# Reciprocal square root helper for all RMS norms: ScalarE square root seed with one Newton step in place of the integer seed with three steps

A Trainium2 kernel in Tile, reviewed for correctness before it was run.

## The reference

~~~python
import jax
import jax.numpy as jnp
from jax import lax
import numpy as np
D_MODEL = 2048
BATCH = 1
SEQ = 256
DEPTH = 2
MLSTM_HEADS = 4
MLSTM_V_DIM = D_MODEL // (2 * MLSTM_HEADS)
MLSTM_QK_DIM = MLSTM_V_DIM // 2
MLSTM_CHUNK = 64
CONV_WIDTH = 4
HEAD_DIM = 64
ATTN_HEADS = D_MODEL // (2 * HEAD_DIM)
KV_HEADS = 4
WINDOW = 128
ATTN_BLOCK = WINDOW
D_FF = 4 * D_MODEL
NORM_EPS = 1e-6
N_MOD = 6
MLSTM_QK_W = MLSTM_HEADS * MLSTM_QK_DIM
MLSTM_V_W = MLSTM_HEADS * MLSTM_V_DIM
ATTN_Q_W = ATTN_HEADS * HEAD_DIM
ATTN_KV_W = KV_HEADS * HEAD_DIM
D_MIX = MLSTM_V_W + ATTN_Q_W
IN_SIZES = (MLSTM_QK_W, MLSTM_QK_W, MLSTM_V_W, MLSTM_V_W, MLSTM_HEADS, MLSTM_HEADS, ATTN_Q_W, ATTN_KV_W, ATTN_KV_W)
D_IN = sum(IN_SIZES)
kernel_name = 'hymba_mlstm_swa_sink_alibi_sandwich_adaln'
def rms_norm(x, g):
    xf = x.astype(jnp.float32)
    y = xf * lax.rsqrt(jnp.mean(xf * xf, axis=-1, keepdims=True) + NORM_EPS)
    return (y * g.astype(jnp.float32)).astype(x.dtype)
def causal_depthwise_conv(x, w, b):
    y = lax.conv_general_dilated(
        x, w[:, None, :].astype(x.dtype), window_strides=(1,),
        padding=((CONV_WIDTH - 1, 0),), dimension_numbers=('NWC', 'WIO', 'NWC'),
        feature_group_count=x.shape[-1])
    return y + b.astype(x.dtype)
def mlstm_chunkwise(q, k, v, i_pre, f_pre):
    B, S, H, Dk = q.shape
    Dv = v.shape[-1]
    L = MLSTM_CHUNK
    NC = S // L
    q = q.reshape(B, NC, L, H, Dk) * (Dk ** -0.5)
    k = k.reshape(B, NC, L, H, Dk)
    v = v.reshape(B, NC, L, H, Dv)
    ig = i_pre.reshape(B, NC, L, H)
    b = jnp.cumsum(jax.nn.log_sigmoid(f_pre).reshape(B, NC, L, H), axis=2)
    b_end = b[:, :, -1]
    a = b_end[:, :, None] - b + ig
    m_loc = jnp.max(a, axis=2)
    kw = k * jnp.exp(a - m_loc[:, :, None])[..., None]
    C_loc = jnp.einsum('bclhk,bclhv->bchkv', kw, v)
    n_loc = jnp.sum(kw, axis=2)
    def step(carry, inp):
        C, n, m = carry
        be, ml, Cl, nl = inp
        m_new = jnp.maximum(be + m, ml)
        s_prev = jnp.exp(be + m - m_new)
        s_loc = jnp.exp(ml - m_new)
        C_new = s_prev[..., None, None] * C + s_loc[..., None, None] * Cl
        n_new = s_prev[..., None] * n + s_loc[..., None] * nl
        return (C_new, n_new, m_new), (C, n, m)
    init = (jnp.zeros((B, H, Dk, Dv), q.dtype), jnp.zeros((B, H, Dk), q.dtype), jnp.zeros((B, H), q.dtype))
    xs = tuple(jnp.moveaxis(t, 1, 0) for t in (b_end, m_loc, C_loc, n_loc))
    _, (C_prev, n_prev, m_prev) = lax.scan(step, init, xs)
    C_prev = jnp.moveaxis(C_prev, 0, 1)
    n_prev = jnp.moveaxis(n_prev, 0, 1)
    m_prev = jnp.moveaxis(m_prev, 0, 1)
    causal = jnp.tril(jnp.ones((L, L), dtype=bool))
    Dlog = b[:, :, :, None, :] - b[:, :, None, :, :] + ig[:, :, None, :, :]
    Dlog = jnp.where(causal[None, None, :, :, None], Dlog, -jnp.inf)
    inter = b + m_prev[:, :, None, :]
    m_t = jnp.maximum(inter, jnp.max(Dlog, axis=3))
    Pqk = jnp.exp(Dlog - m_t[:, :, :, None, :]) * jnp.einsum('bcthd,bcshd->bctsh', q, k)
    s_inter = jnp.exp(inter - m_t)
    num = (jnp.einsum('bctsh,bcshv->bcthv', Pqk, v)
           + s_inter[..., None] * jnp.einsum('bcthd,bchdv->bcthv', q, C_prev))
    den = jnp.sum(Pqk, axis=3) + s_inter * jnp.einsum('bcthd,bchd->bcth', q, n_prev)
    h = num / jnp.maximum(jnp.abs(den), jnp.exp(-m_t))[..., None]
    return h.reshape(B, S, H, Dv)
def sliding_window_sink_attention(q, k, v, sinks):
    B, S, Hq, Dh = q.shape
    Hkv = k.shape[2]
    G = Hq // Hkv
    T = ATTN_BLOCK
    NB = S // T
    f32 = jnp.float32
    qb = q.astype(f32).reshape(B, NB, T, Hkv, G, Dh) * (Dh ** -0.5)
    def banded(t):
        tb = t.astype(f32).reshape(B, NB, T, Hkv, Dh)
        prev = jnp.pad(tb, ((0, 0), (1, 0), (0, 0), (0, 0), (0, 0)))[:, :-1]
        return jnp.concatenate([prev, tb], axis=2)
    kb, vb = banded(k), banded(v)
    scores = jnp.einsum('bnqhgd,bnkhd->bnhgqk', qb, kb)
    r = jnp.arange(T)[:, None]
    u = jnp.arange(2 * T)[None, :]
    dist = r + T - u
    key_pos = jnp.arange(NB)[:, None] * T + jnp.arange(2 * T)[None, :] - T
    valid = ((dist >= 0) & (dist < WINDOW))[None] & (key_pos >= 0)[:, None, :]
    slopes = jnp.exp2(-8.0 * (jnp.arange(Hq, dtype=f32) + 1.0) / Hq).reshape(Hkv, G)
    alibi = -slopes[:, :, None, None] * dist.astype(f32)
    scores = jnp.where(valid[None, :, None, None], scores + alibi[None, None], -jnp.inf)
    sink = sinks.astype(f32).reshape(Hkv, G)[None, None, :, :, None, None]
    m = jnp.maximum(jnp.max(scores, axis=-1, keepdims=True), sink)
    p = jnp.exp(scores - m)
    probs = p / (jnp.sum(p, axis=-1, keepdims=True) + jnp.exp(sink - m))
    out = jnp.einsum('bnhgqk,bnkhd->bnqhgd', probs, vb)
    return out.reshape(B, S, Hq, Dh)
def token_mixer(h, w_in, conv_w, conv_b, b_i, b_f, g_mlstm_head, g_attn_out, attn_sinks, w_out):
    B, S, _ = h.shape
    f32 = jnp.float32
    proj = h @ w_in
    offs = [int(o) for o in np.cumsum(IN_SIZES)[:-1]]
    q_m, k_m, v_m, o_m, i_pre, f_pre, q_a, k_a, v_a = jnp.split(proj, offs, axis=-1)
    qk = jax.nn.silu(causal_depthwise_conv(jnp.concatenate([q_m, k_m], axis=-1), conv_w, conv_b))
    q_m, k_m = jnp.split(qk, 2, axis=-1)
    hm = mlstm_chunkwise(
        q_m.reshape(B, S, MLSTM_HEADS, MLSTM_QK_DIM).astype(f32),
        k_m.reshape(B, S, MLSTM_HEADS, MLSTM_QK_DIM).astype(f32),
        v_m.reshape(B, S, MLSTM_HEADS, MLSTM_V_DIM).astype(f32),
        (i_pre + b_i).astype(f32), (f_pre + b_f).astype(f32))
    hm = rms_norm(hm, g_mlstm_head) * jax.nn.sigmoid(o_m.reshape(B, S, MLSTM_HEADS, MLSTM_V_DIM).astype(f32))
    hm = hm.reshape(B, S, MLSTM_V_W).astype(h.dtype)
    ha = sliding_window_sink_attention(
        q_a.reshape(B, S, ATTN_HEADS, HEAD_DIM),
        k_a.reshape(B, S, KV_HEADS, HEAD_DIM),
        v_a.reshape(B, S, KV_HEADS, HEAD_DIM), attn_sinks)
    ha = rms_norm(ha.reshape(B, S, ATTN_Q_W), g_attn_out).astype(h.dtype)
    return jnp.concatenate([hm, ha], axis=-1) @ w_out
def squared_relu_mlp(h, w_up, w_down):
    return jnp.square(jax.nn.relu(h @ w_up)) @ w_down
def setup_inputs(seed: int = 0) -> dict:
    key = jax.random.key(seed)
    ks = jax.random.split(key, 24)
    nrm = jax.random.normal
    L = DEPTH
    def gain(k, shape):
        return 1.0 + 0.05 * nrm(k, shape, jnp.float32)
    return {
        'x': nrm(ks[0], (BATCH, SEQ, D_MODEL), jnp.float32),
        'c': nrm(ks[1], (BATCH, D_MODEL), jnp.float32),
        'w_ada': 0.5 * D_MODEL ** -0.5 * nrm(ks[2], (L, D_MODEL, N_MOD * D_MODEL), jnp.float32),
        'b_ada': 0.02 * nrm(ks[3], (L, N_MOD * D_MODEL), jnp.float32),
        'g_pre_mix': gain(ks[4], (L, D_MODEL)),
        'g_post_mix': gain(ks[5], (L, D_MODEL)),
        'g_pre_mlp': gain(ks[6], (L, D_MODEL)),
        'g_post_mlp': gain(ks[7], (L, D_MODEL)),
        'w_in': D_MODEL ** -0.5 * nrm(ks[8], (L, D_MODEL, D_IN), jnp.float32),
        'conv_w': CONV_WIDTH ** -0.5 * nrm(ks[9], (L, CONV_WIDTH, 2 * MLSTM_QK_W), jnp.float32),
        'conv_b': 0.02 * nrm(ks[10], (L, 2 * MLSTM_QK_W), jnp.float32),
        'b_i': 0.1 * nrm(ks[11], (L, MLSTM_HEADS), jnp.float32),
        'b_f': jnp.linspace(3.0, 6.0, MLSTM_HEADS, dtype=jnp.float32)[None, :] + 0.1 * nrm(ks[12], (L, MLSTM_HEADS), jnp.float32),
        'g_mlstm_head': gain(ks[13], (L, MLSTM_HEADS, MLSTM_V_DIM)),
        'g_attn_out': gain(ks[14], (L, ATTN_Q_W)),
        'attn_sinks': 0.5 * nrm(ks[15], (L, ATTN_HEADS), jnp.float32),
        'w_out': D_MIX ** -0.5 * nrm(ks[16], (L, D_MIX, D_MODEL), jnp.float32),
        'w_up': D_MODEL ** -0.5 * nrm(ks[17], (L, D_MODEL, D_FF), jnp.float32),
        'w_down': D_FF ** -0.5 * nrm(ks[18], (L, D_FF, D_MODEL), jnp.float32),
    }
def reference(x, c, w_ada, b_ada, g_pre_mix, g_post_mix, g_pre_mlp, g_post_mlp, w_in, conv_w, conv_b,
              b_i, b_f, g_mlstm_head, g_attn_out, attn_sinks, w_out, w_up, w_down):
    c_act = jax.nn.silu(c)
    for l in range(DEPTH):
        mod = c_act @ w_ada[l] + b_ada[l]
        shift_a, scale_a, gate_a, shift_m, scale_m, gate_m = [m[:, None, :] for m in jnp.split(mod, N_MOD, axis=-1)]
        h = rms_norm(x, g_pre_mix[l]) * (1.0 + scale_a) + shift_a
        y = token_mixer(h, w_in[l], conv_w[l], conv_b[l], b_i[l], b_f[l], g_mlstm_head[l],
                        g_attn_out[l], attn_sinks[l], w_out[l])
        x = x + gate_a * rms_norm(y, g_post_mix[l])
        h = rms_norm(x, g_pre_mlp[l]) * (1.0 + scale_m) + shift_m
        y = squared_relu_mlp(h, w_up[l], w_down[l])
        x = x + gate_m * rms_norm(y, g_post_mlp[l])
    return x
_drawn_inputs = setup_inputs
def setup_inputs(seed=0):
    import zlib
    import numpy as np
    out = dict(_drawn_inputs(seed))
    spreads = {}
    factors = {'g_post_mlp': 2.854,
     'conv_b': 8.0,
     'b_i': 64.0,
     'g_mlstm_head': 21.615,
     'g_attn_out': 11.638,
     'g_post_mix': 2.751,
     'attn_sinks': 3.57}
    for name, (base, spread) in spreads.items():
        noise = np.random.default_rng([zlib.crc32(name.encode()), seed]).standard_normal(out[name].shape)
        drawn = base * np.exp(spread * noise) if base else spread * noise
        out[name] = jnp.asarray(drawn.astype(out[name].dtype))
    for name, factor in factors.items():
        out[name] = (out[name] * factor).astype(out[name].dtype)
    return out
~~~

## The kernel before

This version passed the check below.

Parts that the change does not touch are left out, as marked.

~~~python
from contextlib import ExitStack, nullcontext
import concourse.bass as bass
import concourse.tile as tile
from concourse import mybir
from concourse._compat import with_exitstack
F32 = mybir.dt.float32
F32R = mybir.dt.float32r
BF16 = mybir.dt.bfloat16
I32 = mybir.dt.int32
AF = mybir.ActivationFunctionType
ALU = mybir.AluOpType
AX = mybir.AxisListType
PSUM = bass.MemoryType.PSUM
P = 128
D = 2048
KT = D // P
S = 256
DEPTH = 2
EPS = 1e-6
NH = 4
DK = 128
DV = 256
BIG = 1e30
NL = 234
O_GPM, O_GPL, O_CW, O_CB, O_GM, O_GA, O_SK, O_BI = 0, 16, 32, 64, 72, 80, 88, 104
O_BA, O_GQM, O_GQL = 106, 202, 218
NCOL = DEPTH * NL
K_ID, K_DIST, K_CAUS = 0, 128, 512
NCONST = 640
@with_exitstack
def hymba_kernel(ctx: ExitStack, tc: tile.TileContext, x_d, c_d, cols_d, cons_d, wada_d,
                 wst_d, wsu_d, win_d, wg_d, wout_d, wup_d, wdn_d, out_d):
    nc = tc.nc
    V, A, T, G = nc.vector, nc.scalar, nc.tensor, nc.gpsimd
    def pool(name, bufs=1, **kw):
        return ctx.enter_context(tc.tile_pool(name=name, bufs=bufs, **kw))
    cp = pool("const")
    xp = pool("xres")
    rawp = pool("raw", bufs=6)
    hip = pool("whi", bufs=4)
    lop = pool("wlo", bufs=4)
    htp = pool("ht", bufs=4)
    yp = pool("y", bufs=8)
    gpp = pool("gp", bufs=1)
    colp = pool("modcols", bufs=1)
    smp = pool("small", bufs=4)
    jkp = pool("junk", bufs=1)
    drp = pool("gates", bufs=2, space=bass.MemoryType.DRAM)
    ps_mm = pool("ps_mm", bufs=4, space=PSUM)
    ps_x = pool("ps_x", bufs=4, space=PSUM)
    x = xp.tile([P, 2, D], F32, name="x")
    cols = cp.tile([P, NCOL], F32, name="cols")
    cons = cp.tile([P, NCONST], F32, name="cons")
    cact = cp.tile([P, D], F32, name="cact")
    zrow = cp.tile([4, P], F32, name="zrow")
    orow = cp.tile([4, P], F32, name="orow")
    ident = cons[:, K_ID:K_ID + P]
    dist = cons[:, K_DIST:K_DIST + 384]
    caus = cons[:, K_CAUS:K_CAUS + P]
    G.memset(zrow, 0.0)
    G.memset(orow, 1.0)
    YW = 2 * (DV + 1)
    CH = [slice(c * 512, (c + 1) * 512) for c in range(4)]
    TK = [slice(0, P), slice(P, S)]
    def ytile(name):
        return yp.tile([P, YW], F32, tag="y", name=name)[:, 0:512]
    def both_parts(name):
        return htp.tile([P, 4, 2, S], F32R, tag="ht", name=name)
    def square_sum(src, acc, name, **kw):
        jk = jkp.tile([P, 512], BF16, tag="jk", name=name)
        return A.activation(jk[:, :src.shape[-1]], src, AF.Square, accum_out=acc, **kw).ins
    def lcol(l, off, n):
        base = l * NL + off
        return cols[:, base:base + n]
    hold = {"hi": None, "lo": None, "ada": None}
    def rsqrt(ssq, n_over, n, name):
        v, y, t = [smp.tile([P, n], F32, tag=f"rs_{a}", name=f"{name}_{a}") for a in "vyt"]
        V.tensor_scalar(v, ssq, 1.0 / n_over, EPS, ALU.mult, ALU.add)
        V.tensor_scalar(y.bitcast(I32), v.bitcast(I32), -0.5, 1597463007.0, ALU.mult, ALU.add)
        V.tensor_scalar(v, v, -0.5, None, ALU.mult)
        for _ in range(3):
            if n == 1:
                V.tensor_scalar(t, y, y, v, ALU.mult, ALU.mult)
            else:
                V.tensor_tensor(t, y, y, ALU.mult)
                V.tensor_tensor(t, t, v, ALU.mult)
            last = V.scalar_tensor_tensor(y, t, 1.5, y, ALU.add, ALU.mult)
        hold["ada"] = last.ins
        return y
    SHA, SCA, GTA, SHM, SCM, GTM = range(6)
    plan = []
    def halves(kind, l, u, src):
        return [("w", [((kind, l, u), 8 * i)], src[i]) for i in range(2)]
    def ada_items(l, vs, j0=0, j1=KT // 2):
        return [("a", l, v, jp) for jp in range(j0, j1) for v in vs]
    def weave(ws, *segments):
        at = {}
        for ads, start, upto in segments:
            for k, a in enumerate(ads):
                at.setdefault(start + int(k * (upto - start) / len(ads)), []).append(a)
        for n, w in enumerate(ws):
            plan.append(w)
            plan.extend(at.pop(n, []))
        assert not at
    UV0, UKV, UQ0, UQ1, UQM, UKM, UV1, UO0, UO1 = range(9)
    FIRST = (UV0, UKV, UQ0, UQ1)
    NUP = (4, 2)
    LAST = (0, 1, 2, 3)
    for l in range(DEPTH):
        ins = [halves("in", l, u, win_d[l, u]) for u in range(9)]
        if l:
            mix_w = [ins[UV0][0], ins[UKV][0], ins[UV0][1], ins[UKV][1]] + sum(ins[2:], [])
        else:
            mix_w = sum((ins[u] for u in range(9) if u not in FIRST), [])
        mix_w += [h for c in range(4) for h in halves("out", l, c, wout_d[l, c])]
        ups = [halves("up", l, u, wup_d[l, u]) for u in range(16)]
        dns = [[("w", [(("dn", l, (e, c)), 0)], wdn_d[l, e, c]) for c in range(4)] for e in range(8)]
        mlp_w = []
        for e in range(8):
            mlp_w += sum(ups[max(2 * e + 2, NUP[l]):2 * e + 3], []) + dns[e] + sum(ups[max(2 * e + 3, NUP[l]):2 * e + 4], [])
        n0 = len(mix_w)
        if l == 0:
            for e in range(8):
                plan += ada_items(l, (SCA, SHA), e, e + 1)
                plan.append(("w", [(("in", l, u), 2 * e) for u in FIRST], wst_d[e]))
            ada = ada_items(0, (SCM, SHM))
            weave(mix_w, (ada_items(0, (GTA,)), 0, 8), (ada[:10], 8, n0 - 2))
            plan += [ups[u][0] for u in range(4)]
            for e, (a0, a1) in zip(range(4, 8), ((10, 11), (11, 12), (12, 14), (14, 16))):
                plan += ada[a0:a1]
                plan.append(("w", [(("up", l, u), 2 * e) for u in LAST], wsu_d[e - 4]))
            weave(mlp_w, (ada_items(0, (GTM,)) + ada_items(1, (SCA, SHA)) + ada_items(1, (SCM,)), 2, 50))
        else:
            weave(mix_w, (ada_items(1, (GTA,)), 3, 12), (ada_items(1, (SHM,)), 12, n0 - 3))
            weave([ups[u][h] for h in range(2) for u in range(2)] + mlp_w, (ada_items(1, (GTM,)), 4, 40))
    loads, subs, ada_fifo = [], [], []
    for it in plan:
        for h in range(2):
            if it[0] == "a":
                _, l, v, jp = it
                ada_fifo.append((len(loads), l, v, 2 * jp + h))
                loads.append(wada_d[l, v, 2 * jp + h])
            else:
                nb = len(it[1])
                blocks = [(it[1][0][0], it[1][0][1] + 4 * h)] if nb == 1 else it[1][nb // 2 * h:nb // 2 * (h + 1)]
                w = 4 // len(blocks)
                for i, (unit, kt) in enumerate(blocks):
                    subs += [(len(loads), unit, kt + k, w * i + k) for k in range(0, w, 2)]
                loads.append(it[2][h])
    LA, RING, AHEAD = 2, 4, 5
    raws, splits = {}, {}
    st = {"load": 0, "split": 0, "mm": 0}
    modc = [colp.tile([P, 6, KT], F32, name=f"modc{l}") for l in range(DEPTH)]
    modn = {}
    def load_to(n):
        while st["load"] <= min(n, len(loads) - 1):
            k = st["load"]
            raw = rawp.tile([P, 2048], F32, tag="raw", name=f"raw{k}")
            nc.sync.dma_start(raw, loads[k])
            raws[k] = raw
            st["load"] += 1
    def behind(what):
        return tc.issue_after(hold[what]) if hold[what] is not None else nullcontext()
    def ada_op():
        k, l, v, j = ada_fifo.pop(0)
        load_to(k + AHEAD)
        w = raws[k]
        with behind("ada"):
            V.scalar_tensor_tensor(w, w, 1.0, cact, ALU.mult, ALU.mult, accum_out=modc[l][:, v, j:j + 1])
        n = modn[l, v] = modn.get((l, v), 0) + 1
        gate = v in (GTA, GTM)
        if n % (KT if gate else 2):
            return
        j0 = 0 if gate else n - 2
        m = modc[l][:, v, j0:n]
        V.tensor_tensor(m, m, lcol(l, O_BA + 16 * v + j0, n - j0), ALU.add)
        if v in (SCA, SCM):
            g = lcol(l, (O_GPM if v == SCA else O_GPL) + j0, n - j0)
            V.scalar_tensor_tensor(m, m, 1.0, g, ALU.add, ALU.mult)
        if gate:
            V.tensor_tensor(m, m, lcol(l, O_GQM if v == GTA else O_GQL, KT), ALU.mult)
    def ada_until(l, *vs, n=KT):
        while any(modn.get((l, v), 0) < n for v in vs):
            ada_op()
    def split():
        s = st["split"]
        n, unit, kt, k0 = subs[s]
        while ada_fifo and ada_fifo[0][0] < n - 3:
            ada_op()
        load_to(n + AHEAD)
        raw = raws[n][:, k0 * 512:(k0 + 2) * 512].rearrange("p (a b) -> p a b", a=2)
        hi = hip.tile([P, 2, 512], F32R, tag="whi", name=f"whi{s}")
        lo = lop.tile([P, 2, 512], F32R, tag="wlo", name=f"wlo{s}")
        with behind("hi"):
            A.activation(hi, raw, AF.Copy)
        if ada_fifo and ada_fifo[0][0] < n:
            ada_op()
        with behind("lo"):
            V.tensor_tensor(lo, raw, hi.bitcast(F32), ALU.subtract)
        splits[s] = (unit, kt, hi, lo)
        st["split"] += 1
    def prefill(n=LA):
        while st["split"] < min(st["mm"] + n, len(subs)):
            split()
    def take():
        s = st["mm"]
        st["mm"] += 1
        return splits.pop(s)
    class Task:
        def __init__(self, gen):
            self.gen, self.done = gen, False
            tasks.append(self)
        def advance(self):
            try:
                next(self.gen)
            except StopIteration:
                self.done = True
                tasks.remove(self)
        def finish(self):
            n = 0
            while not self.done:
                n += 1
                assert n < 500
                self.advance()
                if n > 3:
                    side()
    tasks = []
    live = {"x": 0, "w": 0, "t": 0, "q": 0}
    def side():
        for t in list(tasks):
            if not t.done:
                t.advance()
    def xalloc(name):
        live["x"] += 1
        assert live["x"] <= 4, name
        return ps_x.tile([P, 512], F32, tag="x", name=name)
    def xdone(n=1):
        live["x"] -= n
    class Unit:
        def __init__(self, name, unit, nk, act, body, spare=False, banks=2):
            self.unit, self.nk, self.act, self.body, self.spare = unit, nk, act, body, spare
            self.started = [False] * banks
            if spare:
                self.ps = [xalloc(f"{name}_{b}") for b in range(banks)]
            else:
                self.ps = [ps_mm.tile([P, 512], F32, tag="mm", name=f"{name}_{b}") for b in range(banks)]
        def mm(self, slab, **kw):
            unit, kt0, hi, lo = slab
            assert unit == self.unit, (unit, self.unit)
            for k in range(2):
                xh, xl = self.act(kt0 + k)
                self.body(self, xh, xl, hi[:, k, :], lo[:, k, :], kt0 + k, **kw)
        def slabs(self, n):
            for _ in range(n):
                prefill(LA + 1)
                side()
                self.mm(take())
        def slabs_by_token(self, between):
            prefill(RING)
            four = [take() for _ in range(4)]
            for s in four:
                side()
                self.mm(s, toks=(0,))
            between()
            for s in four:
                self.mm(s, toks=(1,))
        def run(self):
            self.slabs(self.nk // 2)
            return self.ps
        def products(self, o, b, pairs, kt):
            last = kt == self.nk - 1
            for i, (a, w) in enumerate(pairs):
                T.matmul(o, a, w, start=not self.started[b], stop=last and i == 2, skip_group_check=True)
                self.started[b] = True
    def body_xs(u, xh, xl, wh, wl, kt, toks=(0, 1)):
        for tok in toks:
            h, l_ = xh[:, TK[tok]], xl[:, TK[tok]]
            u.products(u.ps[tok], tok, ((h, wh), (l_, wh), (h, wl)), kt)
    def body_ws(u, xh, xl, wh, wl, kt):
        for j in range(4):
            cs = slice(j * P, (j + 1) * P)
            u.products(u.ps[j // 2][:, (j % 2) * S:(j % 2) * S + S], j // 2,
                       ((wh[:, cs], xh), (wh[:, cs], xl), (wl[:, cs], xh)), kt)
    def body_wide(u, xh, xl, wh, wl, kt):
        for j in range(4):
            cs = slice(j * P, (j + 1) * P)
            T.matmul(u.ps[j], wh[:, cs], u.act.both(kt), start=kt == 0, stop=False, skip_group_check=True)
            T.matmul(u.ps[j][:, 0:S], wl[:, cs], xh, start=False, stop=kt == u.nk - 1, skip_group_check=True)
# ... lines 289 to 299 left out
    def gate_rows(l, v):
# ... lines 301 to 304 left out
        row = smp.tile([P, 4, P], F32, tag="hf", bufs=2, name=f"grow{l}_{v}")[0:KT, 0, :]
        V.tensor_copy(row, ps[0:KT, 0:P])
        xdone()
        dr = drp.tile([KT, P], F32, tag="gdr", name=f"gdr{l}_{v}")
        nc.sync.dma_start(dr, row)
        gp = gpp.tile([P, D], F32, tag="gp", name=f"gp{l}_{v}")
        nc.sync.dma_start(gp, dr.rearrange("a b -> (a b)").partition_broadcast(P))
        gps[l, v] = gp
    class PreNorm:
# ... lines 314 to 316 left out
        def update(self, tok, store=False):
            if self.yg is None:
                return
            tot = smp.tile([P, 1], F32, tag="ssq1", name=f"sst{self.tag}_{tok}")
            V.tensor_reduce(tot, self.ssy[:, tok, :], AX.X, ALU.add)
            r = rsqrt(tot, D, 1, f"rp{self.tag}_{tok}")
            for c in range(4):
                xc = x[:, tok, CH[c]]
                V.scalar_tensor_tensor(xc, self.yg[c][tok], r, xc, ALU.mult, ALU.add)
                if store:
                    nc.sync.dma_start(out_d[tok, :, CH[c]], xc)
        def norm(self, tok):
            self.update(tok)
            tag = self.tag
            sq = smp.tile([P, 4], F32, tag="ssq4", name=f"sq{tag}_{tok}")
            for c in range(4):
                last_sq = square_sum(x[:, tok, CH[c]], sq[:, c:c + 1], f"jk{tag}_{tok}_{c}")
            ssq = smp.tile([P, 1], F32, tag="ssq1", name=f"ssq{tag}_{tok}")
            V.tensor_reduce(ssq, sq, AX.X, ALU.add)
            r = rsqrt(ssq, D, 1, f"rn{tag}_{tok}")
            for c in range(4):
                o = self.xn[c, tok] = ytile(f"xn{tag}_{c}_{tok}")
                if c % 2:
                    A.activation(o, x[:, tok, CH[c]], AF.Copy, scale=r)
                else:
                    last_xn = V.tensor_scalar(o, x[:, tok, CH[c]], r, None, ALU.mult).ins
            return last_sq, last_xn
        def group(self, g, tok):
# ... lines 345 to 352 left out
            hf = smp.tile([P, 4, P], F32, tag="hf", bufs=2, name=f"hf{tag}_{g}_{tok}")
# ... lines 354 to 361 left out
        def turn_in(self, xnT, tok, g0=0):
            for g in range(g0, 4):
# ... lines 364 to 368 left out
                if g % 2:
                    A.activation(o, p4, AF.Copy)
                else:
                    V.tensor_copy(o, p4)
                xdone()
        def modulate(self, e, xnT, hfp):
# ... lines 375 to 379 left out
            hf = hfp.tile([P, 2, S], F32, tag="r", name=f"hfs{tag}_{e}")
            for k in range(2):
# ... lines 382 to 384 left out
                if k % 2:
                    A.activation(hf[:, k, :], src, AF.Identity, bias=sc, scale=gc)
                else:
                    V.tensor_scalar(hf[:, k, :], src, gc, sc, ALU.mult, ALU.add)
            A.activation(hh, hf, AF.Copy)
            V.tensor_tensor(hl, hf, hh.bitcast(F32), ALU.subtract)
# ... lines 391 to 395 left out
    def turn(last_mm, evac, nrm, make, staged=None):
        def mid():
            evac(0)
            hold["hi"], hold["lo"] = nrm.norm(0)
            nrm.group(0, 0)
            nrm.group(1, 0)
        last_mm(mid)
        evac(1)
        hold["ada"] = nrm.norm(1)[1]
        nrm.group(0, 1)
        nrm.group(1, 1)
        units = [make[0]()]
        units[0].slabs_by_token(lambda: None)
        hold.update(hi=None, lo=None)
        if staged:
            order, wide, small, done = staged
            xnT = {g: wide.tile([P, 4, S], F32, tag="sl", name=f"xnT{nrm.tag}_{g}") for g in (2, 3)}
# ... lines 413 to 431 left out
    crow = gpp.tile([P, D], F32, tag="gp", name="crow")[0:1, :]
# ... lines 433 to 446 left out
    for l in range(DEPTH):
        L = str(l)
        def unit(u, body, nm, spare=False):
            return Unit(f"{nm}{L}", ("in", l, u), KT, hT, body, spare)
        if l == 0:
            with tc.tile_pool(name="start", bufs=1) as stp, tc.tile_pool(name="start2", bufs=2) as stp2:
                xnT = [stp.tile([P, 4, S], F32, name=f"xnT{g}") for g in range(4)]
# ... lines 454 to 464 left out
        qkp = mix.enter_context(tc.tile_pool(name="qk" + L, bufs=3))
        vp = mix.enter_context(tc.tile_pool(name="v" + L, bufs=1))
        tp = mix.enter_context(tc.tile_pool(name="tmp" + L, bufs=2))
        fl = {}
        def walloc(name, count=1):
            live["w"] += count
            assert live["w"] <= 7, name
            return tp.tile([P, 384], F32, tag="w", bufs=7, name=name)
        def talloc(name):
            live["t"] += 1
            assert live["t"] <= 3, name
            return tp.tile([P, 2, S], F32, tag="t2k", bufs=3, name=name)
        ha = {}
        kaT = vp.tile([P, 2, S], F32, name=f"kaT{L}")
        vat = vp.tile([P, 2, S], F32, name=f"vat{L}")
        ssa = smp.tile([P, 2, 4], F32, tag="ssa", name=f"ssa{L}")
        mx, nm, sm, es = [vp.tile([P, 16, 2], F32, name=f"{n}{L}") for n in ("mx", "nm", "sm", "es")]
# ... lines 482 to 487 left out
        def evac_qa(un, u):
            live["q"] += 1
            qa = qkp.tile([P, 4, S], F32, tag="qk", name=f"qa{L}_{u}")
# ... lines 491 to 498 left out
        def swa_pair(h, po):
# ... lines 500 to 509 left out
            for a, g in enumerate(heads):
                V.scalar_tensor_tensor(s[a], dist, -(2.0 ** (-8.0 * (g + 1) / 16.0)), pss[a][:, 0:384],
                                       ALU.mult, ALU.add)
                xdone()
                V.tensor_reduce(mx[:, g, 0:1], s[a][:, 0:P], AX.X, ALU.max)
# ... lines 515 to 540 left out
        def swa_out(g, po):
# ... lines 542 to 544 left out
            for b in range(2):
                V.tensor_tensor(esg[:, :, :, b], nmg[:, :, :, b], skg, ALU.add)
            A.activation(esg, esg, AF.Exp)
            V.tensor_tensor(smg, smg, esg, ALU.add)
            V.reciprocal(smg, smg)
            yield
# ... lines 551 to 561 left out
            for b in range(2):
                jk = jkp.tile([P, 512], BF16, tag="jk", name=f"jka{L}_{g}_{b}")
# ... lines 564 to 566 left out
        def swa():
# ... lines 568 to 597 left out
            sst = smp.tile([P, 2], F32, tag="ssq2", name=f"ssat{L}")
            V.tensor_reduce(sst, ssa, AX.X, ALU.add)
            ra = rsqrt(sst, 1024, 2, f"ra{L}")
            yield
# ... lines 602 to 606 left out
        def conv_silu(ps, u, out_scale):
# ... lines 608 to 610 left out
            z = qkp.tile([P, 4, S], F32, tag="qk", name=f"z{L}_{u}")
            for j in range(4):
# ... lines 613 to 616 left out
                for d in range(1, 4):
                    V.scalar_tensor_tensor(z[:, j, d:], pj[:, :S - d], w[:, 3 - d:4 - d], z[:, j, d:],
                                           ALU.mult, ALU.add)
                yield
            while live["t"] > 1:
# ... lines 622 to 631 left out
        wg = tp.tile([P, KT, 8], F32, tag="wg", bufs=1, name=f"wg{L}")
        wgh = tp.tile([P, KT, 8], F32R, tag="wgh", bufs=1, name=f"wgh{L}")
        wgl = tp.tile([P, KT, 8], F32R, tag="wgl", bufs=1, name=f"wgl{L}")
        gc = vp.tile([P, 20], F32, name=f"gc{L}")
        mp = vp.tile([4, 1], F32, name=f"mp{L}")
        def gates():
# ... lines 638 to 651 left out
            r1 = smp.tile([P, 2, S], F32, tag="hf", bufs=2, name=f"rows1{L}")
            r2 = smp.tile([P, 2, S], F32, tag="hf", bufs=2, name=f"rows2{L}")
# ... lines 654 to 656 left out
            t1, fg = r3[0:4, 0, :], r3[0:4, 1, :]
            V.tensor_scalar(both, psg[0:8, 0:S], lcol(l, O_BI, 1)[0:8], None, ALU.add)
            xdone()
            yield
# ... lines 661 to 669 left out
            yield
            V.tensor_scalar(t2, t1, 1.0, None, ALU.add)
            yield
            A.activation(lf, t2, AF.Ln)
            V.scalar_tensor_tensor(t1, t2, -1.0, t1, ALU.add, ALU.subtract)
            V.reciprocal(t2, t2)
            V.tensor_tensor(t1, t1, t2, ALU.mult)
# ... lines 677 to 679 left out
            for c in range(2):
                V.tensor_tensor_scan(bc[:, TK[c]], orow, lf[:, TK[c]], 0.0, ALU.mult, ALU.add)
            yield
            u_, m_, emm, g_, ub = both[0:4], lf, fg, t2, t1
            V.tensor_tensor(u_, u_, bc, ALU.subtract)
            V.tensor_scalar(ub[:, TK[0]], u_[:, TK[0]], bc[:, P - 1:P], None, ALU.add)
            V.tensor_tensor_scan(g_[:, TK[0]], zrow, u_[:, TK[0]], 0.0, ALU.add, ALU.max)
            V.tensor_tensor(mp, bc[:, P - 1:P], g_[:, P - 1:P], ALU.add)
            V.tensor_tensor_scan(g_[:, TK[1]], zrow, u_[:, TK[1]], mp, ALU.add, ALU.max)
            V.tensor_tensor(m_, bc, g_, ALU.add)
            yield
            A.activation(emm, m_, AF.Exp, scale=-1.0)
# ... lines 692 to 702 left out
        frs = vp.tile([P, NH, 2], F32, name=f"frs{L}")
        def head(tok, h):
            return va[tok, h // 2][:, h % 2, 0:DV]
        def evac_v(ps, u):
            for tok in range(2):
                v_ = yp.tile([P, YW], F32, tag="y", name=f"va{L}_{tok}_{u}").rearrange("p (h d) -> p h d", h=2)
# ... lines 709 to 712 left out
        def mlstm_weights(h):
# ... lines 714 to 716 left out
            for c in range(2):
                V.tensor_tensor(tm[:, TK[c]], pg[:, TK[c]], caus, ALU.add)
            V.tensor_copy(tm[:, S:S + P], pg[:, TK[1]])
            xdone()
# ... lines 721 to 746 left out
        def mlstm_out():
            while ("E", NH - 1) not in fl or (1, 1) not in va or "swa" not in fl:
                yield
            for h in range(NH):
                while live["x"] > 2:
                    yield
                ssm = smp.tile([P, 2], F32, tag="ssm", name=f"ssm{L}_{h}")
                rd = smp.tile([P, 2], F32, tag="rd", name=f"rd{L}_{h}")
# ... lines 755 to 761 left out
                dn = smp.tile([P, 2], F32, tag="dn", name=f"dn{L}_{h}")
# ... lines 763 to 793 left out
        def concat(i):
            while ("swa" if i < 2 else ("og", i - 2)) not in fl:
                yield
            gains = lcol(l, O_GA + 4 * i, 4) if i < 2 else lcol(l, O_GM + 4 * (i - 2), 4)
            def src(tok, k):
                if i < 2:
# ... lines 800 to 855 left out
        ssy = smp.tile([P, 2, 4], F32, tag="ssy", name=f"ssy{L}")
# ... lines 857 to 865 left out
        for c in range(4):
# ... lines 867 to 878 left out
            elif c < 3:
                un.run()
            else:
                un.slabs(4)
            if c < 3:
# ... lines 884 to 888 left out
        mlp.enter_context(tc.tile_pool(name="page" + L, bufs=1)).tile([P, 160], F32, name=f"page{L}")
        sp = mlp.enter_context(tc.tile_pool(name="s" + L, bufs=3))
        rp = mlp.enter_context(tc.tile_pool(name="r" + L, bufs=2))
        sT_ = {}
        ysum = [[None, None] for _ in range(4)]
        ssm_ = smp.tile([P, 2, 4], F32, tag="ssy", name=f"ssm_{L}")
        def s_tiles(u):
            sT_[u] = [sp.tile([P, 4, S], F32R, tag=f"s{a}", name=f"s{a}{L}_{u}") for a in "hl"]
            return sT_[u]
        def evac_up(un, u):
            ps = un.ps
            sh, sl = s_tiles(u)
            for b in range(2):
                r = rp.tile([P, 2, S], F32, tag="r", name=f"r{L}_{u}_{b}")
# ... lines 903 to 910 left out
        def evac_up_wide(un, u):
            ps = un.ps
            sh, sl = s_tiles(u)
            for b in range(2):
                r = rp.tile([P, 2, S], F32, tag="r", name=f"r{L}_{u}_{b}")
# ... lines 916 to 918 left out
                for k in range(2):
                    V.tensor_tensor(r[:, k, :], ps[2 * b + k][:, 0:S], r[:, k, :], ALU.add)
                if un.spare:
                    xdone(2)
# ... lines 923 to 926 left out
        def evac_up_tokens(un, u):
            ps = un.ps
            sh, sl = s_tiles(u)
            for tok in range(2):
                r = rp.tile([P, 2, S], F32, tag="r", name=f"r{L}_{u}_{tok}")
# ... lines 932 to 942 left out
        def up_done(u, un):
            tups[u] = Task((evac_up if u else evac_up_tokens)(un, u))
        ups = turn(un.slabs_by_token, lambda tok: evac_out(un.ps, 3, tok), hT2,
                   [lambda u=u: Unit(f"up{L}_{u}", ("up", l, u), KT, hT2, body_ws if u else body_xs, u > 1)
                    for u in range(NUP[l])], None if l else (LAST, sp, rp, up_done))
        if l:
            for u, un in enumerate(ups):
# ... lines 950 to 956 left out
        def evac_down(ps, e, c, tok):
# ... lines 958 to 961 left out
            yt = ysum[c][tok]
            V.tensor_tensor(yt, yt, ps[tok], ALU.add)
            if e == 7:
                square_sum(yt, ssm_[:, tok, c:c + 1], f"jkd{L}_{c}_{tok}")
# ... lines 966 to 980 left out
        for e in range(8):
            if e < 7:
                if 2 * e + 2 >= NUP[l]:
                    up(2 * e + 2)
            else:
                gate_m.finish()
            for c in range(4):
# ... lines 988 to 992 left out
            if e < 7:
                if 2 * e + 3 >= NUP[l]:
                    up(2 * e + 3)
                else:
                    up_done(3, ups[3])
        td.finish()
        def evac_last(tok):
            evac_down(un.ps, 7, 3, tok)
        if l + 1 < DEPTH:
            hT = PreNorm(f"a{l + 1}", l + 1, SCA, SHA, ysum, ssm_)
            starts = turn(un.slabs_by_token, evac_last, hT,
                          [lambda: Unit(f"vm0{l + 1}", ("in", l + 1, UV0), KT, hT, body_xs),
                           lambda: Unit(f"kva{l + 1}", ("in", l + 1, UKV), KT, hT, body_mix)])
        else:
            fin = PreNorm("f", l, 0, 0, ysum, ssm_)
            un.slabs_by_token(lambda: evac_last(0))
# ... lines 1009 to 1012 left out
def kernel(**inputs):
# ... lines 1014 to 1078 left out
    for name, v in feeds.items():
        v = _np.ascontiguousarray(v)
        arrays[f"in_{name}_dram"] = v
        args.append(nc.dram_tensor(f"in_{name}_dram", v.shape, _mybir.dt.from_np(v.dtype), kind="ExternalInput").ap())
    args.append(nc.dram_tensor("out_0_dram", (2, P, D), _mybir.dt.float32, kind="ExternalOutput").ap())
# ... lines 1084 to 1088 left out
~~~

## The change

The change shortens the serial chain inside `rsqrt`, which every RMS norm in the kernel waits on. The seed now comes from a ScalarE `Sqrt` activation instead of the integer bit trick. One Newton step on VectorE, down from three, then polishes the result to fp32 accuracy. The helper keeps its signature, its tiles and the `hold["ada"]` ordering handle.

~~~diff
--- before.py
+++ after.py
@@ -75,18 +75,16 @@
     hold = {"hi": None, "lo": None, "ada": None}
     def rsqrt(ssq, n_over, n, name):
         v, y, t = [smp.tile([P, n], F32, tag=f"rs_{a}", name=f"{name}_{a}") for a in "vyt"]
         V.tensor_scalar(v, ssq, 1.0 / n_over, EPS, ALU.mult, ALU.add)
-        V.tensor_scalar(y.bitcast(I32), v.bitcast(I32), -0.5, 1597463007.0, ALU.mult, ALU.add)
+        A.activation(y, v, AF.Sqrt)
         V.tensor_scalar(v, v, -0.5, None, ALU.mult)
-        for _ in range(3):
-            if n == 1:
-                V.tensor_scalar(t, y, y, v, ALU.mult, ALU.mult)
-            else:
-                V.tensor_tensor(t, y, y, ALU.mult)
-                V.tensor_tensor(t, t, v, ALU.mult)
-            last = V.scalar_tensor_tensor(y, t, 1.5, y, ALU.add, ALU.mult)
-        hold["ada"] = last.ins
+        if n == 1:
+            V.tensor_scalar(t, y, y, v, ALU.mult, ALU.mult)
+        else:
+            V.tensor_tensor(t, y, y, ALU.mult)
+            V.tensor_tensor(t, t, v, ALU.mult)
+        hold["ada"] = V.scalar_tensor_tensor(y, t, 1.5, y, ALU.add, ALU.mult).ins
         return y
     SHA, SCA, GTA, SHM, SCM, GTM = range(6)
     plan = []
     def halves(kind, l, u, src):
~~~

## The check

The check is the build for the chip, then a run in the instruction-level simulator with its race detector on. The run must end, and the outputs must be finite and agree with the reference within bounds. The ways it can end:

A. it passes
B. a data race: two accesses to the same memory (SBUF, PSUM or DRAM) that nothing orders, a PSUM bank conflict among them
C. a semaphore race: a wait that different increments can meet, or an increment or clear that is not ordered with a wait and can change what the wait sees
D. deadlock or hang: instructions wait on each other for ever, whether the build finds the cycle, the simulator stops, or the run times out
E. NaN or inf turns up in an output or on the way
F. wrong values: finite, but they differ from the reference by more than the check allows
G. a read of memory that was never written or still holds another tile's data, or an access out of bounds
H. the build refuses the kernel: no space, an operand or instruction that the hardware rules do not allow, or a check of the builder such as low-precision accumulation
I. the chip stops the program with an error

## The review, before the run

**Numerics of the helper (least trusted place).** The helper must return v^-0.5, where v = ssq/n + EPS. `A.activation(y, v, AF.Sqrt)` writes v^+0.5 into `y`. The next instruction on `y` is the Newton step, and no `V.reciprocal` stands between them or on `v` beforehand. The ScalarE page of the Trainium skill builds an rsqrt from a VectorE reciprocal followed by a `Sqrt` activation. Only the second half is present.

Working it through:
- `v` becomes -0.5v.
- `t` = y·y·(-0.5v) = -0.5v².
- `y` = √v·(1.5 − 0.5v²).
- Relative to v^-0.5, the result is multiplied by v(1.5 − 0.5v²).

That factor is 1 at v = 1 with zero slope, so inputs near 1 look right. It is 0.15 at v = 0.1, negative above v = √3, and about −0.5v³ for large v. For large v, Newton for rsqrt has no chance of converging from there, and only one step runs.

**Where v lies, norm by norm.**
- First pre-norm of `x`: v = 1 ± 0.03, so the error is about 1.5·(v−1)², near 0.1%. This one survives.
- Attention norm `ra`: the output averages many value rows, so v is roughly 0.1 to 0.5. The factor is 0.15 to 0.69. With `g_attn_out` scaled by 11.6, the mean square is 3 to 64 instead of 135.
- mLSTM head norm: its call lies in omitted lines. If it uses the same helper, v near 0.3 gives a factor of 0.44. With the 21.6 gain and the sigmoid, the mean square is about 26.
- Post-mix norm: `w_out` preserves mean square, so v is about 15. The factor is 15·(1.5 − 112) ≈ −1700. With a gain of 2.75 and a gate near 0.3, `update` leaves `x` at rms above 1000.
- Pre-MLP norm: v is about 1e6, so the factor is −0.5e18 and `h` is about 1e18. Squared relu gives about 1e36, still finite.
- MLP post-norm: `square_sum` squares about 1e36, and fp32 ends at 3.4e38, so `ssm_` becomes inf. Then `y` = inf, `t` = −inf and the returned r = −inf. `V.scalar_tensor_tensor(xc, self.yg[c][tok], r, xc, ...)` puts infinities in `x`, and layer 1 turns them into NaN.

The margin is wide. With Y the rms of the mixer output, X after the update is about 0.4·Y⁶ and h is about 0.5·X⁶. The v² inside `t` at the MLP post-norm overflows once X exceeds about 7, which needs Y above about 1.6 in any one of 256 tokens. Typical Y is 3 or more, so staying finite is unlikely.

**Ordering of v, y and t.** ScalarE reads `v`, and VectorE then overwrites it with `V.tensor_scalar(v, v, -0.5, ...)`. VectorE then reads the `y` that ScalarE wrote. All three are pool tiles, so these cross-engine RAW and WAR dependencies are tracked and get semaphores. Safe.

**Slots.** `rs_v`, `rs_y` and `rs_t` keep the same tags, shapes and four buffers. First-write order within each tag is unchanged; only the engine that first writes `rs_y` changes. Safe.

**Cycles through `issue_after`.** `hold["hi"]` is the last Square, which precedes the new Sqrt. Splits held behind it do not feed that Sqrt. `hold["ada"]` is still the helper's last VectorE instruction. ScalarE already sat after `r` through `A.activation(o, ..., AF.Copy, scale=r)`. No new cycle found.

**Operand rules.** `y` and `v` are fp32 SBUF [P, n] tiles starting at partition 0. Activations without an explicit bias are used elsewhere, as in `A.activation(esg, esg, AF.Exp)`. The n == 1 pointer-scalar form and the n == 2 form are unchanged. Legal.

**Uninitialised reads.** `y` is fully written before `t` reads it, and v is at least EPS at first use. Safe.

**Table precision and switching.** The skill's ScalarE page gives `Sqrt` a loose ULP budget, but it measures tens of ULP. One Newton step would absorb that if the seed were a reciprocal. Extra table loads cost only time.

Chances: A 1%, B 1%, C 0.5%, D 2%, E 80%, F 13%, G 0.5%, H 1.5%, I 0.5%.

Forecast: E

## The result

The version produced NaN or inf.

~~~text
NonfiniteError: up0_0_0_3817 has 6394 nonfinite elements, 9.7564697265625%
~~~

## Why

**The fault.** The helper `rsqrt` must return v^-0.5, where v is ssq/n plus `EPS`. The new seed line `A.activation(y, v, AF.Sqrt)` stores v^+0.5, and no reciprocal follows. After `V.tensor_scalar(v, v, -0.5, None, ALU.mult)`, the step computes t = y·y·(−0.5v) = −0.5v². The closing `scalar_tensor_tensor` returns √v·(1.5 − 0.5v²).

Compared with v^-0.5, the result is multiplied by v(1.5 − 0.5v²). That factor is 1 at v = 1, 0 at v = √3, and about −0.5v³ for large v. The first pre-norm, with v close to 1, is nearly right. The later norms are not.

**How it reaches the message.** The name `up0_0_0` comes from `Unit(f"up{L}_{u}", ...)` and `name=f"{name}_{b}"`. It is layer 0, up unit 0, bank 0. That unit uses `body_xs` (`body_ws if u else body_xs`), so bank 0 holds tokens 0 to 127 against 512 columns. This makes 65536 elements, and 6394 of them are 9.7564697265625%.

Two wrong norms in a row precede this tile. Let Y be the rms of a token's mixer output.
- `update` applies r ≈ −0.5·Y⁵. With the gain and gate, the residual becomes X ≈ 0.4·Y⁶.
- `norm` then applies r ≈ −0.5·X⁵, so h is about 0.5·X⁶, or roughly 0.002·Y³⁶.

fp32 ends at 3.4e38, which this reaches at Y of about 13 to 14. With correct inner norms, the gains of 11.638 and 21.615 (the latter under a sigmoid) already put Y near 11.7. Squared in `evac_up_tokens` and transposed back into this tile, the up product can overflow at a much smaller Y. These figures are estimates.

**What the evidence does not settle.** 6394 is not a multiple of 512, so at least one token row is only partly nonfinite. An inf or NaN in a token's h would be expected to spoil its whole row. That suggests finite h overflowing in the squared relu for at least that row.

The message does not say which instruction first overflowed. The lines of the mLSTM head norm are left out, so its share in making Y large cannot be shown. The reference's division by max(|den|, exp(−m)) can make some heads large.

**Repair.** None is shown. The smallest one adds a reciprocal after the seed, keeping the single step:

`A.activation(y, v, AF.Sqrt)` followed by `V.reciprocal(y, y)` (not run).

The seed is then v^-0.5 up to the table error. The ScalarE page of the Trainium skill reports at most 58 ULP measured for sqrt on [1,2). One step squares a relative error of that size, so it falls below fp32 rounding. Taking the reciprocal of `v` before the `Sqrt`, into another tile because the step still needs `v`, would serve as well (not run). Either would cure the cause rather than silence the check. Restoring the old integer seed with three steps is the version that passed.

**What has nothing to do with it.** Cutting three steps to one is not the cause. With this seed, y·√v starts at v, and Newton diverges once that exceeds √5, so extra steps would overflow sooner. The n == 1 and n == 2 forms, the `hold["ada"]` handle, the slots of `rs_v`, `rs_y` and `rs_t`, and the engine ordering play no part in the fault.

## On a chip

Yes, the harm would be real: the ScalarE skill page defines an activation as func(scale·in + bias), so `Sqrt` would give the square root there too, and every norm away from v = 1 would be wrong and fp32 would overflow. This rests on that page and the code; nothing shown tells whether the chip would report the inf or simply return bad outputs.

## The review in hindsight

The review named the cause and the right letter. The deciding step was to compare the exponent of the seed with what the Newton step needs: "no `V.reciprocal` stands between them or on `v` beforehand". It then worked out the factor v(1.5 − 0.5v²) and carried it from norm to norm, which separated E from F.

The real flaw is the site. The review has `h` at "about 1e18", calls the squared relu "still finite", and expects the first inf at the MLP post-norm. The run reports the first up unit's PSUM tile, before the MLP post-norm. The step that went wrong is using "v is about 15" for all tokens; it rests in part on "v near 0.3" for the mLSTM heads, a figure taken without a check.

The reference divides by `jnp.maximum(jnp.abs(den), jnp.exp(-m_t))` and scales `b_i` by 64, so neither arm of that maximum pins v near 0.3. Since `h` goes as about the 36th power of Y, Y should have been given as a range. A rise from 3.9 to about 4.1 moves the overflow to the squared relu.

## What to carry to other kernels

When a seed for an iterative reciprocal or reciprocal square root is replaced, check that the new seed approximates the same function, sign of the exponent included, and multiply the iteration out by hand at v = 0.1, 1 and 10. A wrong seed can look right where inputs are normalised near 1, as in the first norm here. The ScalarE page of the skill pairs `Sqrt` with a VectorE reciprocal, so an rsqrt built with `Sqrt` and no reciprocal deserves suspicion. When errors compound through successive norms, carry a range of magnitudes, because a high power can move the first overflow several stages earlier.
